# A change to a kernel

A Trainium2 kernel in raw Bass. Each change is traced through the code before it is run; then its result is given, and at the end why.

## The inputs

From the reference program:

~~~python
D_MODEL = 1024
BATCH = 1
SEQ = 512
DEPTH = 2
N_A_LAYERS = DEPTH // 2
N_B_LAYERS = DEPTH - N_A_LAYERS
GDN_HEADS = 8
GDN_DK = 128
GDN_DV = 128
D_QK = GDN_HEADS * GDN_DK
D_VA = GDN_HEADS * GDN_DV
GDN_CONV_CH = 2 * D_QK + D_VA
GDN_IN = 2 * D_QK + 2 * D_VA + 2 * GDN_HEADS
CONV_WIDTH = 4
CHUNK = 64
MLA_HEADS = 8
Q_LORA = 512
KV_LORA = 256
D_NOPE = 128
D_ROPE = 64
D_V = 128
ROPE_THETA = 10000.0
Q_BLOCK = 128
N_EXPERTS = 64
TOP_K = 8
N_GROUPS = 8
TOPK_GROUPS = 4
D_EXPERT = 256
D_SHARED = 256
ROUTED_SCALE = 2.5
EXPERT_BLOCK = 128
DN_ALPHA = (2 * DEPTH) ** 0.25
DN_BETA = (8 * DEPTH) ** -0.25
EPS = 1e-6
LN_EPS = 1e-5
F32 = jnp.float32
kernel_name = 'yoco_gdn_mla_moe_deepnorm'
~~~

The reference program's inputs, by name, type and shape:

~~~text
x: float32 [1, 512, 1024]
a_w_in: float32 [1, 1024, 4112]
a_conv_w: float32 [1, 4, 3072]
a_A_log: float32 [1, 8]
a_dt_bias: float32 [1, 8]
a_onorm_w: float32 [1, 128]
a_w_out: float32 [1, 1024, 1024]
b_w_dq: float32 [1, 1024, 512]
b_qnorm_w: float32 [1, 512]
b_w_uq: float32 [1, 512, 1536]
b_w_o: float32 [1, 1024, 1024]
kv_w_dkv: float32 [1024, 320]
kv_norm_w: float32 [256]
kv_w_ukv: float32 [256, 2048]
ln1_g: float32 [2, 1024]
ln1_b: float32 [2, 1024]
ln2_g: float32 [2, 1024]
ln2_b: float32 [2, 1024]
moe_w_router: float32 [2, 1024, 64]
moe_router_bias: float32 [2, 64]
moe_w_gate: float32 [2, 64, 1024, 256]
moe_w_up: float32 [2, 64, 1024, 256]
moe_w_down: float32 [2, 64, 256, 1024]
moe_ws_gate: float32 [2, 1024, 256]
moe_ws_up: float32 [2, 1024, 256]
moe_ws_down: float32 [2, 256, 1024]
~~~

## The kernel

This version passes the check below. Parts that the changes do not touch are left out, as marked.

~~~python
from contextlib import ExitStack
import numpy as np
import concourse.bass as bass
from concourse import mybir
F32 = mybir.dt.float32
F32R = mybir.dt.float32r
U32 = mybir.dt.uint32
I32 = mybir.dt.int32
ALU = mybir.AluOpType
ACT = mybir.ActivationFunctionType
AX = mybir.AxisListType
P = 128
T = 512
TT = T // P
D = 1024
KD = D // P
H = 8
HG = 4
# ... lines 19 to 28 left out
E = 64
GROUPS = 8
# ... lines 31 to 35 left out
HALF = UNIT // 2
# ... lines 37 to 42 stand in the diff
ROUTED_SCALE = 2.5
ALPHA = 4 ** 0.25
EPS = 1e-6
LN_EPS = 1e-5
# ... lines 47 to 53 stand in the diff
    same = i // CHUNK == j // CHUNK
    c = np.zeros((P, N_CONST, P), np.float32)
    c[:, C_ID] = i == j
# ... lines 57 to 67 stand in the diff
        m = (i >> (level + 1) == j >> (level + 1)) & ((i >> level) & 1 == 1) & ((j >> level) & 1 == 0)
        if level == 0:
            c[:, C_M0] = m
# ... lines 71 to 78 left out
        self.sem, self.base = sem, 0
def build(nc, a, out):
    ctx = ExitStack()
    with ctx:
        def sb(name, shape, dt=F32, scope=ctx):
            return scope.enter_context(nc.sbuf_tensor(name, shape, dt))
# ... lines 85 to 91 stand in the diff
        resid = sb("resid", [P, TT, D])
        hT = sb("hT", [P, KD, T])
        eps_col = sb("eps_col", [P, 2])
        ident = const[:, C_ID, :]
        def plane(i):
            return const[:, i, :]
        def planes(i, n=HG):
            return const[:, i:i + 1, :].to_broadcast([P, n, P])
# ... lines 100 to 104 left out
        def link(eng, name, ins):
            if name not in chains:
                chains[name] = sem(f"{name}_own_write")
            c = chains[name]
            c.base += 1
            ins.then_inc(c.sem, 1)
            eng.wait_ge(c.sem, c.base)
# ... lines 112 to 118 left out
        down_ready = sem("down_ready")
# ... lines 120 to 141 left out
        def tail_units(n, layer, w_out):
# ... lines 143 to 152 left out
            down = CH_DOWN * (1 + E) * layer + CH_DOWN
# ... lines 154 to 296 left out
        with nc.Block(name="gdn_projections") as block:
            @block.sync
            def _(sp):
                sp.dma_start(const[:, :, :], a["const"].rearrange("p (n q) -> p n q", q=P)).then_inc(const_in.sem, 16)
# ... lines 301 to 411 left out
            def _(v):
# ... lines 413 to 440 left out
                for c in range(N_QKV):
# ... lines 442 to 448 left out
                    for back in range(1, CONV):
# ... lines 450 to 452 left out
                        ins = nc.vector.scalar_tensor_tensor(out=y[:, back:T], in0=x[:, 0:T - back], scalar=w, in1=y[:, back:T], op0=ALU.mult, op1=ALU.add)
# ... lines 454 to 466 left out
        core = ExitStack()
# ... lines 468 to 476 left out
# ... lines 477 to 486 stand in the diff
# ... lines 487 to 738 left out
        small_in.base = SMALL_0
# ... lines 740 to 789 left out
# ... lines 790 to 803 stand in the diff
        def moe(layer):
            ln = ln2[layer]
            gain = sb(f"ln2_gain_{layer}", [P, D], scope=ln)
            bias = sb(f"ln2_bias_{layer}", [P, D], scope=ln)
            stats = sb(f"ln2_stats_{layer}", [P, TT, 16], scope=ln)
            mo = ExitStack()
            router_bias = sb(f"router_bias_{layer}", [P, E], scope=mo)
            scores = sb(f"scores_{layer}", [P, TT, E], scope=mo)
            biased = sb(f"biased_{layer}", [P, TT, E], scope=mo)
            picked = sb(f"picked_{layer}", [P, TT, E], scope=mo)
# ... lines 814 to 818 left out
            group_score = sb(f"group_score_{layer}", [P, TT, GROUPS], scope=mo)
            group_tmp = sb(f"group_tmp_{layer}", [P, TT, GROUPS], scope=mo)
            ahead = sb(f"ahead_{layer}", [P, TT, GROUPS, GROUPS], scope=mo)
# ... lines 822 to 838 stand in the diff
            gu_l = sb(f"gu_l_{layer}", [P, CH_GU, 2, CH // 2], F32R, scope=mo)
            down_h = sb(f"down_h_{layer}", [P, CH_DOWN, CH], F32R, scope=mo)
# ... lines 841 to 848 left out
            def item_units(r, i, shared):
                n0 = US if shared else U + 3 * r
                def arrived(eng, j):
                    n = n0 + j
                    eng.wait_ge(slot_loaded[n % RING].sem, LOADED * (n // RING + 1) + 2 * LOADED * i)
                return n0 % RING, (n0 + 2) % RING, arrived
            def gate_up_cols(slot, c0, width):
                j, c0 = divmod(c0, HALF)
# ... lines 857 to 870 stand in the diff
                for half in range(2):
                    if r >= 1:
                        pe.wait_ge(xgT_copied.sem, xgT_copied.base + 2 * r - 1 + half + 8 * i)
# ... lines 874 to 929 left out
            def pe_step(pe, r, i, last=False):
# ... lines 931 to 938 stand in the diff
                    pe_down(pe, TT - 1, 0, True)
                pe_hm_T(pe, r, i)
            def act_rows_T(act, r, i):
                for half in range(2):
                    act.wait_ge(xgT_ready.sem, xgT_ready.base + 2 * r + 1 + half + 8 * i)
# ... lines 944 to 946 left out
            def act_gu_hi(act, r, i, parts):
                gate_slot, _, arrived = item_units(r, i, False)
                for c in parts:
                    if c % 2 == 0:
                        arrived(act, c // 2)
                    if r >= 1:
                        act.wait_ge(gu_ready.sem, gu_ready.base + CH_GU * (TT + r - 1) + c + 1 + 4 * CH_GU * i)
                    nc.scalar.copy(gu_h[:, c, :, :], gate_up_cols(gate_slot, c * CH // 2, CH // 2)).then_inc(gu_hi.sem, 1)
# ... lines 955 to 961 left out
            def act_silu(act, r, i, shared=False):
                m = r if shared else TT + r
                act.wait_ge(gu_ready.sem, gu_ready.base + CH_GU * (m + 1) + 4 * CH_GU * i)
                if m >= 2:
                    act.wait_ge(hm_done.sem, hm_done.base + m - 1 + 4 * i)
                nc.scalar.activation(silu_g[:, m % 2, :], bank[m % 2][:, 0:FE], ACT.Silu).then_inc(silu2_done.sem, 1)
            def act_hm_T(act, r, i, shared=False):
                m = r if shared else TT + r
                act.wait_ge(hmT_ready.sem, hmT_ready.base + m + 1 + 4 * i)
                if m >= 2:
# ... lines 972 to 983 stand in the diff
            def act_step(act, r, i, last=False):
# ... lines 985 to 994 left out
                if r >= 1:
# ... lines 996 to 1019 stand in the diff
                if m >= 2:
                    v.wait_ge(hmT_ready.sem, hmT_ready.base + m - 1 + 4 * i)
                nc.vector.tensor_tensor(hm[:, m % 2, :].rearrange("p (j q) -> p q j", j=2), silu_g[:, m % 2, :].rearrange("p (q j) -> p q j", j=2),
                                            bank[m % 2][:, FE:2 * FE].rearrange("p (q j) -> p q j", j=2), ALU.mult).then_inc(hm_done.sem, 1)
# ... lines 1024 to 1042 left out
            def dve_sum(v, tt):
# ... lines 1044 to 1047 left out
                if tt >= 2:
                    v.wait_ge(sum_stored[tt % 2].sem, sum_stored[tt % 2].base + 16)
                for half in range(2):
                    c = slice(half * 512, half * 512 + 512)
# ... lines 1052 to 1062 stand in the diff
                if not last or r + 1 < E:
                    dve_gu_lo(v, r + 1, i, range(CH_GU - 1))
# ... lines 1065 to 1074 stand in the diff
                L = lambda ins: link(v, "dve", ins)
                tt_ = nc.vector.tensor_tensor
                v.wait_ge(bias_in.sem, bias_in.base + 16)
                v.wait_ge(scores_done.sem, scores_done.base + 1)
# ... lines 1079 to 1094 left out
                own = group_score[:, :, :].unsqueeze(3).to_broadcast([P, TT, GROUPS, GROUPS])
# ... lines 1096 to 1110 left out
                for tt in range(TT):
                    last = nc.vector.match_replace(out=picked[:, tt, :], in_to_replace=top8[:, tt, :], in_values=biased[:, tt, :], imm_value=1.1 * NEG)
# ... lines 1113 to 1133 stand in the diff
                if len(sizes) == 1:
# ... lines 1135 to 1140 left out
            def pool_down_lo(pool, r, i, shared=False):
                _, down_slot, _ = item_units(r, i, shared)
                s = 0 if shared else r + 1
# ... lines 1144 to 1156 stand in the diff
                pool.wait_ge(y_done.sem, y_done.base + r + 1 + 4 * i)
                bump(pool)
# ... lines 1159 to 1164 stand in the diff
                pool_rows(pool, r, i, move)
# ... lines 1166 to 1179 left out
            with nc.Block(name=f"moe{layer}") as block:
                @block.sync
                def _(sp):
# ... lines 1183 to 1189 stand in the diff
                    nxt[0] = U + 3 * E
# ... lines 1191 to 1207 left out
                def _(pe):
# ... lines 1209 to 1214 left out
                            last = nc.tensor.matmul(bank[2][:, tt * E:(tt + 1) * E], lhsT=hT[:, k, tt * P:(tt + 1) * P], rhs=w[:, k, :], start=k == 0, stop=k == KD - 1)
# ... lines 1216 to 1240 stand in the diff
                @block.scalar
                def _(act):
                    for tt in range(TT):
                        if tt >= 2:
                            act.wait_ge(rows_stored[tt % 2].sem, rows_stored[tt % 2].base + 16)
                            act.wait_ge(tr_ready.sem, tr_ready.base + 2 * (tt - 1))
                        nc.scalar.copy(y[tt % 2][:, :].rearrange("p (k q) -> p k q", k=KD), resid[:, tt, :].rearrange("p (q k) -> p k q", k=KD)).then_inc(perm_done.sem, 1)
# ... lines 1248 to 1251 left out
                    act.wait_ge(router_ready.sem, router_ready.base + 1)
# ... lines 1253 to 1331 stand in the diff
                @block.sync
                def _(sp):
                    weights = [a[w][layer].rearrange("e (p k) c -> e p (k c)", p=P) for w in ("moe_w_gate", "moe_w_up", "moe_w_down")]
                    def expert(n, e):
# ... lines 1336 to 1367 stand in the diff
                        last.then_inc(ov["rowsT"].sem, 1)
                        pe.wait_ge(ov["rowsT_copied"].sem, ov["rowsT_copied"].base + n + 1 + e)
                        pe.wait_ge(ov["weights"].sem, ov["weights"].base + 48 * (n + 1) + 48 * e)
# ... lines 1371 to 1377 stand in the diff
                        pe.wait_ge(ov["hmT_copied"].sem, ov["hmT_copied"].base + n + 1 + e)
                        for half in range(2):
                            for j in range(2):
# ... lines 1381 to 1387 stand in the diff
                        act.wait_ge(ov["rowsT"].sem, ov["rowsT"].base + n + 1 + e)
                        nc.scalar.copy(hT[:, 0:4, 0:P], heads(bank[2][:, :]))
                        nc.scalar.copy(hT[:, 4:8, 0:P], heads(bank[3][:, :])).then_inc(ov["rowsT_copied"].sem, 1)
                        act.wait_ge(ov["gate_up"].sem, ov["gate_up"].base + n + 1 + e)
# ... lines 1392 to 1416 stand in the diff
                w_dkv = sb("w_dkv", [P, KD, KV_LORA + D_ROPE], scope=ln)
            with nc.Block(name=f"moe_norm{layer}") as block:
                @block.sync
                def _(sp):
                    for tt in range(TT):
                        sp.dma_start(resid[:, tt, :], moe_sum[tt * P:(tt + 1) * P, :]).then_inc(x_in[tt].sem, 16)
# ... lines 1423 to 1502 left out
        with nc.Block(name="mla_projections") as block:
# ... lines 1504 to 1622 left out
            def _(v):
                def rotate(out1, out2, x1, x2, cos, sin, tmp1, tmp2, done):
                    tt_ = nc.vector.tensor_tensor
# ... lines 1626 to 1628 left out
                    ins = tt_(tmp2, x1, sin, ALU.mult)
# ... lines 1630 to 1678 left out
        probs = sb("probs", [P, 3, T], scope=att)
        probsT = sb("probsT", [P, 2, TT, P], scope=att)
# ... lines 1681 to 1695 stand in the diff
            @block.tensor
            def _(pe):
                def attend(n):
                    qt, h = divmod(n, H)
                    pe.wait_ge(pT_copied.sem, pT_copied.base + n + 1)
# ... lines 1701 to 1789 left out
~~~

## The check

Each version is built for the chip and then run in the instruction-level simulator with its race detector on. The run must end, and the outputs must be finite and agree with the reference within bounds. A version can fail by a data race, a semaphore race, a deadlock, NaN or inf, wrong values, a read of memory that it has not written, or a refusal by the build. The simulator fills memory that was never written with NaN and refuses most reads of bytes that still belong to an earlier tile. The race detector takes semaphore waits and drains, with what follows from them, as order. Queue order serves between TensorE's matmuls and transposes, except in the row-tile case below; on another engine it does not order a compute instruction's write after an earlier compute instruction's read, whatever the distance. It also counts as data races, when nothing orders them, two engines on one PSUM bank and 32-partition quadrant, reads included; two matmuls from different row tiles of one tiling mode into one bank and quadrant; and two Pool instructions in which different Q7 cores both read or both write the same 16 partitions, the cores being counted from each operand's start partition. A wait on an engine's compute instruction covers its earlier compute instructions. Most reads of SBUF or PSUM bytes last written under another tensor's name are refused, padding included.

## Change 1, to the kernel above

~~~diff
--- before.py
+++ after.py
@@ -37,6 +37,7 @@
 LOADED = 32
 CAP = P
 ROWS_MOVED = (64, 80, P)
+SLOTS = CAP // 2
 CH_GU = 4
 CH_DOWN = 2
 CH = 1024
@@ -47,7 +48,7 @@
 NEG = -3.0e38
 LEVELS = 6
 ATT_SCALE = QH ** -0.5
-(C_ID, C_CUM, C_INCL, C_AFTER, C_BEFORE, C_ONES, C_IOTA, C_CAUSAL, C_TOK, C_LOW, C_M0, C_MT) = range(12)
+(C_ID, C_CUM, C_INCL, C_AFTER, C_ONES, C_CAUSAL, C_TOK, C_LOW, C_M0, C_MT) = range(10)
 N_CONST = C_MT + LEVELS
 def constants():
     i, j = np.arange(P)[:, None], np.arange(P)[None, :]
@@ -57,11 +58,9 @@
     c[:, C_CUM] = same & (i <= j)
     c[:, C_INCL] = same & (i >= j)
     c[:, C_AFTER] = same & (i > j)
-    c[:, C_BEFORE] = i < j
     c[:, C_ONES] = 1
-    c[:, C_IOTA] = np.where(j < CAP, j, -1.0e6) + 0 * i
     c[:, C_CAUSAL] = np.where(j <= i, 0, NEG)
-    c[:, C_TOK, 0:TT] = np.arange(TT)[None, :] * P + i - T
+    c[:, C_TOK, 0:TT] = T - np.arange(TT)[None, :] * P - i
     g = np.arange(GROUPS)
     c[:, C_LOW, 0:GROUPS * GROUPS] = (g[None, :] < g[:, None]).reshape(1, -1)
     for level in range(LEVELS):
@@ -85,7 +84,7 @@
         def sem(name):
             return Count(ctx.enter_context(nc.semaphore(name)))
         bank = [ctx.enter_context(nc.psum_tensor(f"bank{i}", [P, 512], F32)) for i in range(8)]
-        h_rows = nc.dram_tensor("h_rows", (T, D), F32).ap()
+        h_rows = nc.dram_tensor("h_rows", (T, D + E), F32).ap()
         moe_sum = nc.dram_tensor("moe_sum", (T, D), F32).ap()
         const = sb("const", [P, N_CONST, P])
         ring = sb("ring", [P, RING, UNIT])
@@ -477,10 +476,10 @@
         ecol = sb("ecol", [P, 2, 2 * HG], scope=core)
         beta_eg = sb("beta_eg", [P, 2, HG], scope=core)
         core_sems = {n: sem(n) for n in (
-            "gates_ready", "gates_exp", "decay_arg", "decay_exp", "kk_ready", "lower_done", "lowT_ready", "lowT_copied",
+            "gates_ready", "gates_exp", "decay_arg", "kk_ready", "lower_done", "lowT_ready", "lowT_copied",
             "xy_done", "mask_done", "prod_ready", "prod_copied", "xy_ready", "ktok_ready", "k_scaled", "vq_scaled",
             "uw_ready", "uw_copied", "ws_ready", "vnew_done", "scan_ready", "state_decayed", "state_done", "o_copied")}
-        (gates_ready, gates_exp, decay_arg, decay_exp, kk_ready, lower_done, lowT_ready, lowT_copied,
+        (gates_ready, gates_exp, decay_arg, kk_ready, lower_done, lowT_ready, lowT_copied,
          xy_done, mask_done, prod_ready, prod_copied, xy_ready, ktok_ready, k_scaled, vq_scaled,
          uw_ready, uw_copied, ws_ready, vnew_done, scan_ready, state_decayed, state_done, o_copied) = core_sems.values()
         NS = 2 * TT
@@ -790,14 +789,14 @@
         tr_copied.base += 2 * TT
         gated.close()
         gdn.close()
-        names = ("perm_done", "scores_done", "sel_done", "rank_ready", "rank_done", "xg_cleared", "silu2_done", "hm_done",
-                 "hmT_ready", "hmT_copied", "sum_done", "rows_stored0", "rows_stored1", "onehot_done", "list_ready", "list_copied",
-                 "xgT_ready", "xgT_hi", "hmT_hi", "xgT_copied", "out_list_done", "y_done", "scattered", "pool_tick", "bias_in",
+        names = ("perm_done", "scores_done", "sel_done", "count_ready", "count_done", "xg_cleared", "silu2_done", "hm_done",
+                 "hmT_ready", "hmT_copied", "sum_done", "rows_stored0", "rows_stored1", "w_done", "w_stored", "token_done", "token_T", "lists_done",
+                 "slots_ready", "index_done", "gather_idx_done", "out_idx_done", "xgT_ready", "xgT_hi", "hmT_hi", "xgT_copied", "slot_w_done", "y_done", "scattered", "pool_tick", "bias_in",
                  "gathered0", "gathered1", "sum_stored0", "sum_stored1")
         m_ = {name: sem(name) for name in names}
-        (perm_done, scores_done, sel_done, rank_ready, rank_done, xg_cleared, silu2_done, hm_done,
-         hmT_ready, hmT_copied, sum_done, rows_stored0, rows_stored1, onehot_done, list_ready, list_copied,
-         xgT_ready, xgT_hi, hmT_hi, xgT_copied, out_list_done, y_done, scattered, pool_tick, bias_in,
+        (perm_done, scores_done, sel_done, count_ready, count_done, xg_cleared, silu2_done, hm_done,
+         hmT_ready, hmT_copied, sum_done, rows_stored0, rows_stored1, w_done, w_stored, token_done, token_T, lists_done,
+         slots_ready, index_done, gather_idx_done, out_idx_done, xgT_ready, xgT_hi, hmT_hi, xgT_copied, slot_w_done, y_done, scattered, pool_tick, bias_in,
          gathered0, gathered1, sum_stored0, sum_stored1) = m_.values()
         gathered, sum_stored, rows_stored = (gathered0, gathered1), (sum_stored0, sum_stored1), (rows_stored0, rows_stored1)
         LOOP = (E - 8) // 4
@@ -822,17 +821,20 @@
             ties = sb(f"ties_{layer}", [P, TT, GROUPS, GROUPS], scope=mo)
             top8 = sb(f"top8_{layer}", [P, TT, 8], scope=mo)
             w_sum = sb(f"w_sum_{layer}", [P, TT], scope=mo)
-            entry = sb(f"entry_{layer}", [P, TT, E, 2], scope=mo)
-            rank = sb(f"rank_{layer}", [P, TT, E], scope=mo)
+            slot_weight = sb(f"slot_weight_{layer}", [P, TT, E], scope=mo)
+            token_at = sb(f"token_at_{layer}", [P, 2, 2, E], scope=mo)
+            remaining = sb(f"remaining_{layer}", [P, 2, T // 2], scope=mo)
+            lists = sb(f"lists_{layer}", [P, SLOTS], scope=mo)
+            spread = sb(f"spread_{layer}", [P, SLOTS, 2], scope=mo)
+            counts2 = sb(f"counts2_{layer}", [P, 2, E], scope=mo)
             most = sb(f"most_{layer}", [P, 1], scope=mo)
             most_int = sb(f"most_int_{layer}", [P, 1], I32, scope=mo)
             counts = sb(f"counts_{layer}", [P, E], I32, scope=mo)
-            onehot = sb(f"onehot_{layer}", [P, 2, TT, P], scope=mo)
-            list_idx = sb(f"list_idx_{layer}", [P, 4], U32, scope=mo)
-            list_w = sb(f"list_w_{layer}", [P, 4], scope=mo)
+            index_all = sb(f"index_all_{layer}", [P, E], U32, scope=mo)
+            gather_idx = sb(f"gather_idx_{layer}", [P, 2], U32, scope=mo)
             out_idx = sb(f"out_idx_{layer}", [P, 2], U32, scope=mo)
-            out_w = sb(f"out_w_{layer}", [P, 2], scope=mo)
-            xg = [sb(f"xg{b}_{layer}", [P, D], scope=mo) for b in range(2)]
+            slot_w = sb(f"slot_w_{layer}", [P, 4], scope=mo)
+            xg = [sb(f"xg{b}_{layer}", [P, D + E], scope=mo) for b in range(2)]
             xgT_h = sb(f"xgT_h_{layer}", [P, 2, KD, P], F32R, scope=mo)
             xgT_l = sb(f"xgT_l_{layer}", [P, 2, KD, P], F32R, scope=mo)
             gu_h = sb(f"gu_h_{layer}", [P, CH_GU, 2, CH // 2], F32R, scope=mo)
@@ -857,14 +859,22 @@
                 return ring[:, slot + j, :].rearrange("p (g c) -> p g c", g=2)[:, :, c0:c0 + width]
             def bump(pool):
                 pool.sem_inc(pool_tick.sem, 1)
-            def pe_gather_list(pe, r, i):
-                pe.wait_ge(onehot_done.sem, onehot_done.base + r + 1 + 4 * i)
-                if r >= 1:
-                    pe.wait_ge(list_copied.sem, list_copied.base + r + 4 * i)
-                for tt in range(TT):
-                    last = nc.tensor.matmul(bank[5][:, 0:2], lhsT=onehot[:, r % 2, tt, :], rhs=entry[:, tt, bass.ds(r + 4 * i, 1), :].rearrange("p e c -> p (e c)"),
-                                            start=tt == 0, stop=tt == TT - 1)
-                last.then_inc(list_ready.sem, 1)
+            def pe_tokens_T(pe):
+                pe.wait_ge(token_done.sem, token_done.base + 1)
+                for j in range(2):
+                    last = nc.tensor.transpose(bank[5][:, j * P:(j + 1) * P], token_at[:, j, :, :].rearrange("p h e -> p (h e)"), ident)
+                last.then_inc(token_T.sem, 1)
+            def pe_counts(pe):
+                pe.wait_ge(sel_done.sem, sel_done.base + 1)
+                for h in range(2):
+                    for j in range(2):
+                        last = nc.tensor.matmul(bank[3][:, h * E:(h + 1) * E], lhsT=plane(C_ONES), rhs=picked[:, 2 * h + j, :], start=j == 0, stop=j == 1)
+                last.then_inc(count_ready.sem, 1)
+            def pe_slots(pe, lists_wait, done):
+                lists_wait(pe)
+                for h in range(2):
+                    last = nc.tensor.matmul(bank[5][:, T // 2:T // 2 + E], lhsT=spread[:, :, :].rearrange("p s h -> p (s h)"), rhs=const[:, C_ID, h * E:(h + 1) * E], start=h == 0, stop=h == 1)
+                last.then_inc(done.sem, 1)
             def pe_rows_T(pe, r, i):
                 g = gathered[r % 2]
                 pe.wait_ge(g.sem, g.base + 16 * (r // 2 + 1) + 32 * i)
@@ -931,8 +941,6 @@
                 if not last or r + 1 < E:
                     pe_rows_T(pe, r + 1, i)
                 pe_gate_up(pe, r, i)
-                if not last or r + 3 < E:
-                    pe_gather_list(pe, r + 3, i)
                 if r >= 1:
                     pe_down(pe, r - 1, i)
                 else:
@@ -972,12 +980,12 @@
                     act.wait_ge(down_ready.sem, down_ready.base + m - 1 + 4 * i)
                 nc.scalar.copy(hmT_h[:, m % 2, :, :], heads(bank[4][:, 0:2 * P])).then_inc(hmT_hi.sem, 1)
             def act_result(act, r, i):
-                act.wait_ge(out_list_done.sem, out_list_done.base + r + 1 + 4 * i)
+                act.wait_ge(slot_w_done.sem, slot_w_done.base + r + 1 + 4 * i)
                 act.wait_ge(down_ready.sem, down_ready.base + TT + r + 1 + 4 * i)
                 if r < 2:
                     act.wait_ge(sum_stored[r % 2].sem, sum_stored[r % 2].base + 32)
-                nc.scalar.activation(y[r % 2][:, 0:512], bank[6][:, :], ACT.Copy, scale=out_w[:, r % 2:r % 2 + 1])
-                nc.scalar.activation(y[r % 2][:, 512:1024], bank[7][:, :], ACT.Copy, scale=out_w[:, r % 2:r % 2 + 1]).then_inc(y_done.sem, 1)
+                nc.scalar.activation(y[r % 2][:, 0:512], bank[6][:, :], ACT.Copy, scale=slot_w[:, r % 4:r % 4 + 1])
+                nc.scalar.activation(y[r % 2][:, 512:1024], bank[7][:, :], ACT.Copy, scale=slot_w[:, r % 4:r % 4 + 1]).then_inc(y_done.sem, 1)
             def act_store_sum(act, tt):
                 act.wait_ge(sum_done.sem, sum_done.base + tt + 1)
                 act.dma_start(moe_sum[tt * P:(tt + 1) * P, :], y[tt % 2][:, :]).then_inc(sum_stored[tt % 2].sem, 16)
@@ -996,24 +1004,21 @@
                     act_result(act, r - 1, i)
                 else:
                     act_store_sum(act, TT - 1)
-            def dve_onehot(v, r, i):
-                if r >= 2:
-                    v.wait_ge(list_ready.sem, list_ready.base + r - 1 + 4 * i)
-                nc.vector.tensor_tensor(onehot[:, r % 2, :, :], planes(C_IOTA, TT), rank[:, :, bass.ds(r + 4 * i, 1)].to_broadcast([P, TT, P]), ALU.is_equal).then_inc(onehot_done.sem, 1)
-            def dve_list(v, r, i):
-                v.wait_ge(list_ready.sem, list_ready.base + r + 1 + 4 * i)
+            def dve_slot_w(v, r, i):
+                g = gathered[r % 2]
+                v.wait_ge(g.sem, g.base + 16 * (r // 2 + 1) + 32 * i)
                 if r >= 4:
-                    v.wait_ge(gathered[r % 2].sem, gathered[r % 2].base + 16 * (r // 2 - 1) + 32 * i)
-                    v.wait_ge(out_list_done.sem, out_list_done.base + r - 3 + 4 * i)
-                nc.vector.tensor_single_scalar(list_idx[:, r % 4:r % 4 + 1], bank[5][:, 0:1], float(T), ALU.add)
-                nc.vector.tensor_copy(list_w[:, r % 4:r % 4 + 1], bank[5][:, 1:2]).then_inc(list_copied.sem, 1)
-            def dve_out_list(v, r, i):
-                v.wait_ge(list_copied.sem, list_copied.base + r + 1 + 4 * i)
-                if r >= 2:
-                    v.wait_ge(y_done.sem, y_done.base + r - 1 + 4 * i)
-                    v.wait_ge(scattered.sem, scattered.base + 16 * (r - 1) + 64 * i)
-                nc.vector.tensor_copy(out_idx[:, r % 2:r % 2 + 1], list_idx[:, r % 4:r % 4 + 1])
-                nc.vector.tensor_copy(out_w[:, r % 2:r % 2 + 1], list_w[:, r % 4:r % 4 + 1]).then_inc(out_list_done.sem, 1)
+                    v.wait_ge(y_done.sem, y_done.base + r - 3 + 4 * i)
+                nc.vector.tensor_copy(slot_w[:, r % 4:r % 4 + 1], xg[r % 2][:, bass.ds(D + r + 4 * i, 1)]).then_inc(slot_w_done.sem, 1)
+            def dve_extract(v, first, rounds, own):
+                for n in range(first, first + rounds):
+                    own(nc.vector.max(lists[:, 8 * n:8 * n + 8], remaining[:, n % 2, :]))
+                    own(nc.vector.match_replace(out=remaining[:, (n + 1) % 2, :], in_to_replace=lists[:, 8 * n:8 * n + 8], in_values=remaining[:, n % 2, :], imm_value=0.0))
+            def dve_spread(v, done):
+                nc.vector.tensor_copy(spread[0:E, :, 0], lists[0:E, :])
+                nc.vector.tensor_copy(spread[E:P, :, 1], lists[E:P, :]).then_inc(done.sem, 1)
+            def dve_index(v, done):
+                nc.vector.tensor_scalar(index_all[:, :], bank[5][:, T // 2:T // 2 + E], -1.0, float(T), ALU.mult, ALU.add).then_inc(done.sem, 1)
             def dve_product(v, r, i, shared=False):
                 m = r if shared else TT + r
                 v.wait_ge(silu2_done.sem, silu2_done.base + m + 1 + 4 * i)
@@ -1052,11 +1057,10 @@
                     ins = nc.vector.scalar_tensor_tensor(out=y[tt % 2][:, c], in0=resid[:, tt, c], scalar=ALPHA, in1=bank[6 + half][:, :], op0=ALU.mult, op1=ALU.add)
                 ins.then_inc(sum_done.sem, 1)
             def dve_step(v, r, i, last=False):
-                if not last or r + 3 < E:
-                    dve_onehot(v, r + 3, i)
                 if r >= 1:
                     dve_down_lo(v, r - 1, i)
                 if not last or r + 1 < E:
+                    dve_slot_w(v, r + 1, i)
                     dve_rows_T(v, r + 1, i)
                 if r >= 1:
                     dve_hm_T(v, r - 1, i)
@@ -1065,10 +1069,6 @@
                 dve_product(v, r, i)
                 if not last or r + 1 < E:
                     dve_gu_lo(v, r + 1, i, [CH_GU - 1])
-                if r >= 1:
-                    dve_out_list(v, r - 1, i)
-                if not last or r + 3 < E:
-                    dve_list(v, r + 3, i)
                 if r == 0:
                     dve_sum(v, TT - 1)
             def dve_route(v):
@@ -1113,21 +1113,21 @@
                 L(last)
                 tt_(picked[:, :, :], picked[:, :, :], biased[:, :, :], ALU.not_equal).then_inc(sel_done.sem, 1)
                 v.wait_ge(sel_done.sem, sel_done.base + 1)
+                tt_(token_at[:, :, :, :], picked[:, :, :].rearrange("p (h j) e -> p j h e", h=2), const[:, C_TOK, 0:TT].rearrange("p (h j) -> p j h", h=2).unsqueeze(3).to_broadcast([P, 2, 2, E]), ALU.mult).then_inc(token_done.sem, 1)
                 L(tt_(biased[:, :, :], scores[:, :, :], picked[:, :, :], ALU.mult))
                 L(nc.vector.tensor_reduce(w_sum[:, :], biased[:, :, :], AX.X, ALU.add))
                 L(nc.vector.tensor_single_scalar(w_sum[:, :], w_sum[:, :], 1e-20, ALU.add))
                 L(nc.vector.reciprocal(w_sum[:, :], w_sum[:, :]))
                 L(nc.vector.tensor_single_scalar(w_sum[:, :], w_sum[:, :], ROUTED_SCALE, ALU.mult))
-                tt_(entry[:, :, :, 1], biased[:, :, :], w_sum[:, :].unsqueeze(2).to_broadcast([P, TT, E]), ALU.mult)
-                L(nc.vector.tensor_copy(entry[:, :, :, 0], const[:, C_TOK, 0:TT].unsqueeze(2).to_broadcast([P, TT, E])))
-            def dve_rank(v):
+                tt_(slot_weight[:, :, :], biased[:, :, :], w_sum[:, :].unsqueeze(2).to_broadcast([P, TT, E]), ALU.mult).then_inc(w_done.sem, 1)
+            def dve_counts(v):
                 L = lambda ins: link(v, "dve", ins)
-                v.wait_ge(rank_ready.sem, rank_ready.base + 1)
-                L(nc.vector.scalar_tensor_tensor(out=rank[:, :, :], in0=bank[3][:, 0:TT * E].rearrange("p (t e) -> p t e", e=E), scalar=1.0, in1=picked[:, :, :], op0=ALU.add, op1=ALU.mult))
-                L(nc.vector.tensor_single_scalar(rank[:, :, :], rank[:, :, :], -1.0, ALU.add))
-                nc.vector.tensor_copy(counts[:, :], bank[3][:, TT * E:TT * E + E])
-                L(nc.vector.reduce_max(most[:, :], bank[3][:, TT * E:TT * E + E], AX.X))
-                nc.vector.tensor_copy(most_int[:, :], most[:, :]).then_inc(rank_done.sem, 1)
+                v.wait_ge(count_ready.sem, count_ready.base + 1)
+                L(nc.vector.tensor_copy(counts2[:, :, :], bank[3][:, 0:2 * E].rearrange("p (h e) -> p h e", h=2)))
+                L(nc.vector.tensor_tensor(counts2[:, 0, :], counts2[:, 0, :], counts2[:, 1, :], ALU.max))
+                nc.vector.tensor_single_scalar(counts[:, :], counts2[:, 0, :], 2.0, ALU.mult)
+                L(nc.vector.reduce_max(most[:, :], counts2[:, 0, :], AX.X))
+                nc.vector.tensor_copy(most_int[:, :], most[:, :]).then_inc(count_done.sem, 1)
             def pool_rows(pool, r, i, move, sizes=ROWS_MOVED, tokens=None):
                 if tokens is None:
                     tokens = pool.value_load(counts[0:1, bass.ds(r + 4 * i, 1)])
@@ -1144,13 +1144,18 @@
                 pool.wait_ge(down_hi.sem, down_hi.base + CH_DOWN * (s + 1) + 4 * CH_DOWN * i)
                 nc.gpsimd.tensor_tensor(down_l[:, 1, :], ring[:, down_slot, CH:2 * CH], down_h[:, 1, :].bitcast(F32), ALU.subtract).then_inc(down_lo.sem, 1)
             def pool_gather(pool, r, i):
-                pool.wait_ge(list_copied.sem, list_copied.base + r + 1 + 4 * i)
-                bump(pool)
                 if r >= 2:
                     pool.wait_ge(xgT_ready.sem, xgT_ready.base + 2 * r - 2 + 8 * i)
                     bump(pool)
+                    pool.wait_ge(slot_w_done.sem, slot_w_done.base + r - 1 + 4 * i)
+                    bump(pool)
+                    pool.wait_ge(gathered[r % 2].sem, gathered[r % 2].base + 16 * (r // 2) + 32 * i)
+                    bump(pool)
+                nc.gpsimd.tensor_copy(gather_idx[:, r % 2:r % 2 + 1], index_all[:, bass.ds(r + 4 * i, 1)]).then_inc(gather_idx_done.sem, 1)
+                pool.wait_ge(gather_idx_done.sem, gather_idx_done.base + r + 1 + 4 * i)
+                bump(pool)
                 def move(n):
-                    pool.indirect_dma_start(out=xg[r % 2][0:n, :], out_offset=None, in_=h_rows, in_offset=bass.IndirectOffsetOnAxis(ap=list_idx[0:n, r % 4:r % 4 + 1], axis=0),
+                    pool.indirect_dma_start(out=xg[r % 2][0:n, :], out_offset=None, in_=h_rows, in_offset=bass.IndirectOffsetOnAxis(ap=gather_idx[0:n, r % 2:r % 2 + 1], axis=0),
                                                    bounds_check=T - 1, oob_is_err=False).then_inc(gathered[r % 2].sem, 16)
                 pool_rows(pool, r, i, move)
             def pool_scatter(pool, r, i):
@@ -1159,6 +1164,13 @@
                 if r >= 1:
                     pool.wait_ge(scattered.sem, scattered.base + 16 * r + 64 * i)
                     bump(pool)
+                if r == 0:
+                    for c in sum_stored:
+                        pool.wait_ge(c.sem, c.base + 32)
+                        bump(pool)
+                nc.gpsimd.tensor_copy(out_idx[:, r % 2:r % 2 + 1], index_all[:, bass.ds(r + 4 * i, 1)]).then_inc(out_idx_done.sem, 1)
+                pool.wait_ge(out_idx_done.sem, out_idx_done.base + r + 1 + 4 * i)
+                bump(pool)
                 def move(n):
                     pool.indirect_dma_start(out=moe_sum, out_offset=bass.IndirectOffsetOnAxis(ap=out_idx[0:n, r % 2:r % 2 + 1], axis=0), in_=y[r % 2][0:n, :], in_offset=None,
                                                    bounds_check=T - 1, oob_is_err=False, compute_op=ALU.add).then_inc(scattered.sem, 16)
@@ -1183,7 +1195,7 @@
                     sp.dma_start(router_bias[:, :], a["moe_router_bias"][layer].partition_broadcast(P)).then_inc(bias_in.sem, 16)
                     for tt in range(TT):
                         sp.wait_ge(perm_done.sem, perm_done.base + tt + 1)
-                        sp.dma_start(h_rows[tt * P:(tt + 1) * P, :], y[tt % 2][:, :]).then_inc(rows_stored[tt % 2].sem, 16)
+                        sp.dma_start(h_rows[tt * P:(tt + 1) * P, 0:D], y[tt % 2][:, :]).then_inc(rows_stored[tt % 2].sem, 16)
                     sp.dma_start(gain[:, :], a["ln2_g"][layer].partition_broadcast(P)).then_inc(small_in.sem, 16)
                     sp.dma_start(bias[:, :], a["ln2_b"][layer].partition_broadcast(P)).then_inc(small_in.sem, 16)
                     load_units(sp, nxt[0], U)
@@ -1216,25 +1228,18 @@
                     last.then_inc(router_ready.sem, 1)
                     pe_gate_up(pe, 0, 0, True)
                     for tt in range(TT):
-                        if tt == 2:
-                            pe.wait_ge(sel_done.sem, sel_done.base + 1)
-                            for t in range(TT):
-                                for s in range(t + 1):
-                                    nc.tensor.matmul(bank[3][:, t * E:(t + 1) * E], lhsT=plane(C_BEFORE if s == t else C_ONES), rhs=picked[:, s, :], start=s == 0, stop=s == t)
-                            for s in range(TT):
-                                last = nc.tensor.matmul(bank[3][:, TT * E:TT * E + E], lhsT=plane(C_ONES), rhs=picked[:, s, :], start=s == 0, stop=s == TT - 1)
-                            last.then_inc(rank_ready.sem, 1)
                         if tt + 1 < TT:
                             pe_gate_up(pe, tt + 1, 0, True)
-                        if tt == 2:
-                            pe_gather_list(pe, 0, 0)
-                            pe_gather_list(pe, 1, 0)
+                        if tt == 0:
+                            pe_tokens_T(pe)
+                        elif tt == 1:
+                            pe_counts(pe)
+                        elif tt == 2:
+                            pe_slots(pe, lambda pe: pe.wait_ge(lists_done.sem, lists_done.base + 1), slots_ready)
                         pe_hm_T(pe, tt, 0, True)
                         if tt >= 1:
                             pe_down(pe, tt - 1, 0, True)
-                        if tt == 2:
-                            pe_gather_list(pe, 2, 0)
-                    pe.wait_ge(rank_done.sem, rank_done.base + 1)
+                    pe.wait_ge(count_done.sem, count_done.base + 1)
                     pe_rows_T(pe, 0, 0)
                     steps(pe, pe_step)
                     pe_down(pe, E - 1, 0)
@@ -1253,79 +1258,88 @@
                     nc.scalar.activation(scores[:, :, :], bank[2][:, 0:TT * E].rearrange("p (t e) -> p t e", e=E), ACT.Sigmoid).then_inc(scores_done.sem, 1)
                     for tt in range(TT):
                         act_silu(act, tt, 0, True)
+                        if tt == 1:
+                            act.wait_ge(w_done.sem, w_done.base + 1)
+                            act.dma_start(h_rows[:, D:D + E].rearrange("(t p) e -> p t e", p=P), slot_weight[:, :, :]).then_inc(w_stored.sem, 16)
                         act_hm_T(act, tt, 0, True)
+                        if tt == 1:
+                            act_gu_hi(act, 0, 0, range(CH_GU))
                         if tt >= 1:
                             act_store_sum(act, tt - 1)
-                        if tt == 2:
-                            act_gu_hi(act, 0, 0, range(CH_GU))
                     act_rows_T(act, 0, 0)
                     steps(act, act_step)
                     act_hm_T(act, E - 1, 0)
                     act_result(act, E - 1, 0)
                 @block.vector
                 def _(v):
+                    nc.vector.memset(spread[:, :, :], 0.0).then_inc(xg_cleared.sem, 1)
                     for b in range(2):
                         nc.vector.memset(xg[b][:, :], 0.0).then_inc(xg_cleared.sem, 1)
                     dve_down_lo(v, 0, 0, True)
                     dve_route(v)
+                    own = lambda ins: link(v, "dve", ins)
                     for tt in range(TT):
-                        if tt == 2:
-                            dve_rank(v)
-                            dve_onehot(v, 0, 0)
-                            dve_onehot(v, 1, 0)
                         dve_product(v, tt, 0, True)
-                        if tt == 2:
-                            dve_list(v, 0, 0)
-                            dve_onehot(v, 2, 0)
-                            dve_list(v, 1, 0)
+                        if tt == 0:
+                            v.wait_ge(token_T.sem, token_T.base + 1)
+                            own(nc.vector.tensor_copy(remaining[:, 0, :], bank[5][:, 0:T // 2]))
                         dve_hm_T(v, tt, 0, True)
+                        if tt == 0:
+                            dve_extract(v, 0, 4, own)
+                        elif tt == 1:
+                            dve_extract(v, 4, 4, own)
+                            dve_spread(v, lists_done)
+                            dve_counts(v)
+                        elif tt == 2:
+                            v.wait_ge(slots_ready.sem, slots_ready.base + 1)
+                            dve_index(v, index_done)
                         if tt >= 1:
                             dve_sum(v, tt - 1)
                         if tt == 2:
-                            dve_list(v, 2, 0)
                             dve_gu_lo(v, 0, 0, range(CH_GU))
+                    dve_slot_w(v, 0, 0)
                     dve_rows_T(v, 0, 0)
                     steps(v, dve_step)
                     dve_down_lo(v, E - 1, 0)
                     dve_hm_T(v, E - 1, 0)
-                    dve_out_list(v, E - 1, 0)
                 @block.gpsimd
                 def _(pool):
                     pool_down_lo(pool, 0, 0, True)
-                    pool.wait_ge(xg_cleared.sem, xg_cleared.base + 2)
+                    pool.wait_ge(xg_cleared.sem, xg_cleared.base + 3)
+                    bump(pool)
+                    pool.wait_ge(w_stored.sem, w_stored.base + 16)
                     bump(pool)
                     for c in rows_stored:
                         pool.wait_ge(c.sem, c.base + 32)
                         bump(pool)
-                    pool.wait_ge(rank_done.sem, rank_done.base + 1)
+                    pool.wait_ge(index_done.sem, index_done.base + 1)
+                    bump(pool)
+                    pool.wait_ge(count_done.sem, count_done.base + 1)
                     for r in range(3):
                         pool_gather(pool, r, 0)
-                    for c in sum_stored:
-                        pool.wait_ge(c.sem, c.base + 32)
-                        bump(pool)
                     steps(pool, pool_step)
                     pool_scatter(pool, E - 1, 0)
                     pool.wait_ge(scattered.sem, scattered.base + 16 * E)
-            for c, n in ((perm_done, TT), (scores_done, 1), (sel_done, 1), (rank_ready, 1), (rank_done, 1), (xg_cleared, 2), (silu2_done, TT + E),
-                         (hm_done, TT + E), (hmT_ready, TT + E), (hmT_copied, TT + E), (sum_done, TT), (rows_stored0, 32), (rows_stored1, 32), (onehot_done, E),
-                         (list_ready, E), (list_copied, E), (xgT_ready, 2 * E), (xgT_copied, 2 * E), (out_list_done, E), (y_done, E),
+            for c, n in ((perm_done, TT), (scores_done, 1), (sel_done, 1), (count_ready, 1), (count_done, 1), (xg_cleared, 3), (silu2_done, TT + E),
+                         (hm_done, TT + E), (hmT_ready, TT + E), (hmT_copied, TT + E), (sum_done, TT), (rows_stored0, 32), (rows_stored1, 32), (w_done, 1), (w_stored, 16),
+                         (token_done, 1), (token_T, 1), (lists_done, 1), (slots_ready, 1), (index_done, 1), (gather_idx_done, E), (out_idx_done, E), (xgT_ready, 2 * E), (xgT_copied, 2 * E), (slot_w_done, E), (y_done, E),
                          (scattered, 16 * E), (bias_in, 16), (gathered0, 8 * E), (gathered1, 8 * E), (sum_stored0, 32), (sum_stored1, 32),
                          (gu_ready, CH_GU * (TT + E)), (down_ready, TT + E), (gu_hi, CH_GU * E), (gu_lo, CH_GU * E), (down_hi, CH_DOWN * (1 + E)), (down_lo, CH_DOWN * (1 + E)),
                          (xgT_hi, 2 * E), (hmT_hi, TT + E), (router_ready, 1), (tr_ready, 2 * TT), (tr_copied, 2 * TT)):
                 c.base += n
             if layer == 0:
                 ov = {name: sem(f"over_{name}") for name in (
-                    "onehot", "list", "index", "gathered", "rowsT", "rowsT_copied", "gate_up", "silu", "product", "hmT", "hmT_copied", "down", "result", "added")}
+                    "own", "lists", "slots", "index", "column", "gathered", "slot_w", "rowsT", "rowsT_copied", "gate_up", "silu", "product", "hmT", "hmT_copied", "down", "result", "added")}
             else:
-                ov = {"onehot": onehot_done, "list": list_ready, "index": list_copied, "gathered": gathered0, "rowsT": xgT_ready, "rowsT_copied": xgT_copied,
+                ov = {"own": sel_done, "lists": lists_done, "slots": slots_ready, "index": index_done, "column": gather_idx_done, "gathered": gathered0, "slot_w": slot_w_done, "rowsT": xgT_ready, "rowsT_copied": xgT_copied,
                       "gate_up": gu_ready, "silu": silu2_done, "product": hm_done, "hmT": hmT_ready, "hmT_copied": hmT_copied, "down": down_ready,
                       "result": y_done, "added": scattered}
             ov["free"], ov["weights"] = sem(f"over_free{layer}"), sem(f"over_weights{layer}")
             def over_passes(eng, before_pass, expert):
                 most_tokens = eng.value_load(most_int[0:1, 0:1])
                 for p in range(1, T // CAP):
-                    with eng.If(most_tokens > CAP * p):
-                        before_pass()
+                    with eng.If(most_tokens > SLOTS * p):
+                        before_pass(p)
                         with eng.Fori(0, E) as e:
                             expert(E * (p - 1), e)
             with nc.Block(name=f"moe_overflow{layer}") as block:
@@ -1336,32 +1350,30 @@
                         sp.wait_ge(ov["free"].sem, ov["free"].base + n + 1 + e)
                         for j in range(3):
                             sp.dma_start(ring[:, j, :], weights[j][bass.ds(e, 1), :, :].rearrange("e p c -> (e p) c")).then_inc(ov["weights"].sem, 16)
-                    over_passes(sp, lambda: None, expert)
+                    over_passes(sp, lambda p: None, expert)
                 @block.vector
                 def _(v):
-                    own = [0]
-                    def next_ranks():
-                        nc.vector.tensor_single_scalar(rank[:, :, :], rank[:, :, :], -float(CAP), ALU.add).then_inc(ov["product"].sem, 1)
-                        own[0] += 1
-                        v.wait_ge(ov["product"].sem, ov["product"].base + E * (own[0] - 1) + own[0])
+                    steps_done = [0]
+                    def own(ins):
+                        steps_done[0] += 1
+                        ins.then_inc(ov["own"].sem, 1)
+                        v.wait_ge(ov["own"].sem, ov["own"].base + steps_done[0])
+                    def next_lists(p):
+                        v.wait_ge(ov["free"].sem, ov["free"].base + E * (p - 1) + 1)
+                        dve_extract(v, 0, SLOTS // 8, own)
+                        dve_spread(v, ov["lists"])
+                        v.wait_ge(ov["slots"].sem, ov["slots"].base + p)
+                        dve_index(v, ov["index"])
                     def expert(n, e):
-                        v.wait_ge(ov["free"].sem, ov["free"].base + n + 1 + e)
-                        nc.vector.tensor_tensor(onehot[:, 0, :, :], planes(C_IOTA, TT), rank[:, :, bass.ds(e, 1)].to_broadcast([P, TT, P]), ALU.is_equal).then_inc(ov["onehot"].sem, 1)
-                        v.wait_ge(ov["list"].sem, ov["list"].base + n + 1 + e)
-                        nc.vector.tensor_single_scalar(list_idx[:, 0:1], bank[5][:, 0:1], float(T), ALU.add)
-                        nc.vector.tensor_copy(list_w[:, 0:1], bank[5][:, 1:2]).then_inc(ov["index"].sem, 1)
+                        v.wait_ge(ov["gathered"].sem, ov["gathered"].base + 16 * (n + 1) + 16 * e)
+                        nc.vector.tensor_copy(slot_w[:, 0:1], xg[0][:, bass.ds(D + e, 1)]).then_inc(ov["slot_w"].sem, 1)
                         v.wait_ge(ov["silu"].sem, ov["silu"].base + n + 1 + e)
                         nc.vector.tensor_tensor(hm[:, 0, :].rearrange("p (j q) -> p q j", j=2), silu_g[:, 0, :].rearrange("p (q j) -> p q j", j=2),
                                                     bank[0][:, FE:2 * FE].rearrange("p (q j) -> p q j", j=2), ALU.mult).then_inc(ov["product"].sem, 1)
-                    over_passes(v, next_ranks, expert)
+                    over_passes(v, next_lists, expert)
                 @block.tensor
                 def _(pe):
                     def expert(n, e):
-                        passes = n // E + 1
-                        pe.wait_ge(ov["onehot"].sem, ov["onehot"].base + n + 1 + e)
-                        for tt in range(TT):
-                            last = nc.tensor.matmul(bank[5][:, 0:2], lhsT=onehot[:, 0, tt, :], rhs=entry[:, tt, bass.ds(e, 1), :].rearrange("p e c -> p (e c)"), start=tt == 0, stop=tt == TT - 1)
-                        last.then_inc(ov["list"].sem, 1)
                         pe.wait_ge(ov["gathered"].sem, ov["gathered"].base + 16 * (n + 1) + 16 * e)
                         for k in range(KD):
                             last = nc.tensor.transpose(bank[2 + k // 4][:, k % 4 * P:(k % 4 + 1) * P], xg[0][:, k * P:(k + 1) * P], ident)
@@ -1371,7 +1383,7 @@
                         for k in range(KD):
                             last = nc.tensor.matmul(bank[0][:, :], lhsT=hT[:, k, 0:P], rhs=ring[:, 0:2, k * FE:(k + 1) * FE], start=k == 0, stop=k == KD - 1)
                         last.then_inc(ov["gate_up"].sem, 1)
-                        pe.wait_ge(ov["product"].sem, ov["product"].base + n + 1 + passes + e)
+                        pe.wait_ge(ov["product"].sem, ov["product"].base + n + 1 + e)
                         for j in range(2):
                             last = nc.tensor.transpose(bank[4][:, j * P:(j + 1) * P], hm[:, 0, j * P:(j + 1) * P], ident)
                         last.then_inc(ov["hmT"].sem, 1)
@@ -1381,7 +1393,7 @@
                                 c = j * D + half * 512
                                 last = nc.tensor.matmul(bank[6 + half][:, :], lhsT=hT[:, j, P:2 * P], rhs=ring[:, 2, c:c + 512], start=j == 0, stop=j == 1)
                         last.then_inc(ov["down"].sem, 1)
-                    over_passes(pe, lambda: None, expert)
+                    over_passes(pe, lambda p: pe_slots(pe, lambda pe: pe.wait_ge(ov["lists"].sem, ov["lists"].base + p), ov["slots"]), expert)
                 @block.scalar
                 def _(act):
                     def expert(n, e):
@@ -1392,25 +1404,27 @@
                         nc.scalar.activation(silu_g[:, 0, :], bank[0][:, 0:FE], ACT.Silu).then_inc(ov["silu"].sem, 1)
                         act.wait_ge(ov["hmT"].sem, ov["hmT"].base + n + 1 + e)
                         nc.scalar.copy(hT[:, 0:2, P:2 * P], heads(bank[4][:, 0:2 * P])).then_inc(ov["hmT_copied"].sem, 1)
+                        act.wait_ge(ov["slot_w"].sem, ov["slot_w"].base + n + 1 + e)
                         act.wait_ge(ov["down"].sem, ov["down"].base + n + 1 + e)
-                        nc.scalar.activation(y[0][:, 0:512], bank[6][:, :], ACT.Copy, scale=list_w[:, 0:1])
-                        nc.scalar.activation(y[0][:, 512:1024], bank[7][:, :], ACT.Copy, scale=list_w[:, 0:1]).then_inc(ov["result"].sem, 1)
-                    over_passes(act, lambda: None, expert)
+                        nc.scalar.activation(y[0][:, 0:512], bank[6][:, :], ACT.Copy, scale=slot_w[:, 0:1])
+                        nc.scalar.activation(y[0][:, 512:1024], bank[7][:, :], ACT.Copy, scale=slot_w[:, 0:1]).then_inc(ov["result"].sem, 1)
+                    over_passes(act, lambda p: None, expert)
                 @block.gpsimd
                 def _(pool):
                     pool.sem_inc(ov["free"].sem, 1)
                     def expert(n, e):
-                        pool.wait_ge(ov["index"].sem, ov["index"].base + n + 1 + e)
+                        nc.gpsimd.tensor_copy(gather_idx[:, 0:1], index_all[:, bass.ds(e, 1)]).then_inc(ov["column"].sem, 1)
+                        pool.wait_ge(ov["column"].sem, ov["column"].base + n + 1 + e)
                         bump(pool)
-                        pool.indirect_dma_start(out=xg[0][:, :], out_offset=None, in_=h_rows, in_offset=bass.IndirectOffsetOnAxis(ap=list_idx[:, 0:1], axis=0),
+                        pool.indirect_dma_start(out=xg[0][:, :], out_offset=None, in_=h_rows, in_offset=bass.IndirectOffsetOnAxis(ap=gather_idx[:, 0:1], axis=0),
                                                        bounds_check=T - 1, oob_is_err=False).then_inc(ov["gathered"].sem, 16)
                         pool.wait_ge(ov["result"].sem, ov["result"].base + n + 1 + e)
                         bump(pool)
-                        pool.indirect_dma_start(out=moe_sum, out_offset=bass.IndirectOffsetOnAxis(ap=list_idx[:, 0:1], axis=0), in_=y[0][:, :], in_offset=None,
+                        pool.indirect_dma_start(out=moe_sum, out_offset=bass.IndirectOffsetOnAxis(ap=gather_idx[:, 0:1], axis=0), in_=y[0][:, :], in_offset=None,
                                                        bounds_check=T - 1, oob_is_err=False, compute_op=ALU.add).then_inc(ov["added"].sem, 16)
                         pool.wait_ge(ov["added"].sem, ov["added"].base + 16 * (n + 1) + 16 * e)
                         pool.sem_inc(ov["free"].sem, 1)
-                    over_passes(pool, lambda: None, expert)
+                    over_passes(pool, lambda p: pool.wait_ge(ov["index"].sem, ov["index"].base + p), expert)
             mo.close()
             if layer == 0:
                 nonlocal w_dkv
@@ -1681,15 +1695,17 @@
         peak = sb("peak", [P, 3], scope=att)
         total = sb("total", [P, 3], scope=att)
         attended = sb("attended", [P, H, T], scope=att)
-        s_ready = sem("s_ready")
-        s_masked = sem("s_masked")
-        peak_done = sem("peak_done")
-        exp_done = sem("exp_done")
-        p_done = sem("p_done")
-        pT_ready = sem("pT_ready")
-        pT_copied = sem("pT_copied")
-        pv_ready = sem("pv_ready")
-        pv_copied = sem("pv_copied")
+        for c in (gates_ready, gates_exp, kk_ready, lower_done, lowT_ready, lowT_copied, ktok_ready, k_scaled, vq_scaled):
+            c.base += NS
+        s_ready = gates_ready
+        s_masked = gates_exp
+        peak_done = kk_ready
+        exp_done = lower_done
+        p_done = lowT_ready
+        pT_ready = lowT_copied
+        pT_copied = ktok_ready
+        pv_ready = k_scaled
+        pv_copied = vq_scaled
         NA = TT * H
         s_bank = (bank[0], bank[1], bank[6])
         with nc.Block(name="mla_attention") as block:
~~~

### Trace

1. Inventory, in diff order.
 - SLOTS = 64. Planes C_BEFORE and C_IOTA go; C_TOK becomes T - token.
 - h_rows widens to D + E columns. decay_exp goes, and the moe semaphores are renamed.
 - Tiles entry, rank, onehot, list_* and out_w go. slot_weight, token_at, remaining, lists, spread, counts2, index_all, gather_idx and slot_w come; xg widens.
 - PE: pe_tokens_T and pe_slots on bank 5, pe_counts on bank 3. DVE: dve_slot_w, dve_extract, dve_spread, dve_index, dve_counts. Pool copies index columns itself. ACT stores slot_weight, and its gu_hi moves to tt == 1.
 - Overflow passes are rebuilt. Attention reuses nine core semaphores.

2. Values of the lists. `token_at` is [p, j, h, e] = picked[2h+j] * (T - (2h+j)*128 - p). The transpose of plane j puts (h, e) on partitions and token p at bank 5 column j*128 + p. Partition 0 holds expert 0, tokens 0..255, as 512..257 or zero; partition 64 holds the same expert, tokens 256..511, as 256..1. All nonzero values are distinct and exact in fp32. match_replace of a listed zero writes zero, so duplicates do no harm.

3. Extraction trips. n=0: max reads remaining[0] into lists[0:8], match_replace writes remaining[1]. n=3 writes remaining[0]; n=7 writes remaining[0]. The first call ends at n=3, the second begins at 4 and reads remaining[0]. An overflow pass begins again at n=0 with remaining[0], which is where n=7 left it. Every instruction goes through `own`, an increment and a wait, so each read follows its write.

4. pe_slots: out[(s h'), e] = spread[e, s, h'] + spread[64+e, s, h']. spread[0:E,:,1] and spread[E:P,:,0] were set by the memset and never rewritten. Slot 2s is first-half entry s, slot 2s+1 second-half. Index is -v + 512; an empty slot gives 512, above bounds T-1, and is skipped. Memset before copy on DVE: many linked waits lie between. The copy on partitions 64.. has input and output starting in the same quadrant.

5. Counts. counts = 2*max(half counts), which covers the last used interleaved row. Passes run if most > 64, 128, 192, and four passes of 64 cover 256 tokens per half. counts2 has links after each write; count_done covers the counts write before it.

6. Weights. `tt_(slot_weight...)` increments w_done; ACT waits w_done, then its DMA puts [p,t,e] at rows t*128+p, columns D..D+63. SP stores columns 0..D-1, disjoint bytes. Pool waits w_stored 16 and both rows_stored 32 before any gather, so all 1088 columns are written. xg is memset over its full width, so rows skipped by bounds stay finite and their scatter is skipped too.

7. Could the start-up order deadlock? PE: gate_up 0, gate_up 1, tokens_T, hm_T 0, gate_up 2, counts, hm_T 1, down 0, gate_up 3, slots, hm_T 2. DVE: route gives token_done before product 0, then waits token_T, then hm_T 0 and extract. At tt=1: product, hm_T 1, extract, lists_done, counts (count_ready came before hm_T 1), sum 0. At tt=2: product, hm_T 2, slots_ready, which PE issues before hm_T 2. No cycle appears.

8. act_gu_hi(0) now precedes store_sum 0. It waits only for ring units U and U+1. `2 * LOADED * i` for 12 units per i gives RING = 6, so those slots' previous units precede the shared expert's three. The release lines are left out; nothing printed makes them depend on ACT's later work. DVE's sum 0 does not need ACT past hm_T 1.

9. Banks. Bank 5: the DVE copy of columns 0:256 is linked before lists_done, which PE awaits before slots. Bank 3: DVE reads it before count_done, and PE waits count_done before rows_T 0. The two count groups are consecutive, each complete before the next start. Per the Trainium skill's PSUM page a start clears bits, not data, so group h=0 keeps its result.

10. Ring of gathers. r=2: xgT_ready 2, slot_w_done 1, gathered0 16: all uses of xg[0] and of gather_idx column 0 by gather 0 are over. Middle r=11, i=4 (expert 27): xgT_ready 20+32 = 52 = 2*26, slot_w_done 10+16 = 26, gathered1 80+128 = 208 = 16*13, which are the odd gathers 1..25. Column copy, then a wait on gather_idx_done r+1: the GPSIMD page's demand for a wait between dependent Pool work is met.

11. slot_w: r writes slot r%4 after y_done r-3, meaning result r-4 has ended. ACT reads after slot_w_done r+1. DVE step r writes slot r+1 after y(r-3), given at ACT step r-2: no cycle. Gather r+3 awaits slot_w(r+1), done in DVE step r ahead of rows_T(r+1).

12. Scatter. sum_stored waits moved from before the steps to r == 0 of the scatter. Both reach 32 once ACT's step 0 stores tile 3; the moe_sum adds begin only after. out_idx is rewritten after scattered 16*r, so its previous readers have finished.

13. Overflow. p=1: DVE waits free 1, extracts, spreads, lists 1; PE slots 1; DVE index 1; Pool waits index 1. Expert e=0: column 1, gathered 16, slot_w 1, product 1, result 1, added 16, free 2. p=2: DVE waits free 65, i.e. all 64 experts over, before index_all is rewritten. Product has no extra increments now, and PE's wait is n+1+e. own reaches 16 per pass. ACT reads slot_w before result, which precedes the next gather. In layer 1 each alias has its base raised by the tuple.

14. Space. Removed: 2048+1024+4096+40 bytes and two const planes, 1024. Added: 1024+1024+2048+256+512+512+256+8+16+512 = 6168. Smaller. Semaphores: moe +6, overflow +3, core -1, attention -9: net -1.

15. Attention aliases: base += NS = 8 for nine core semaphores. It is right if the core raises each once per step; those lines are left out. The printed attention wait uses `.base`. The names chosen are once-per-step stages, and nothing printed contradicts them. No printed remaining line uses decay_exp, C_IOTA or C_BEFORE.

16. Weighing. No fault was found. The riskiest new access is Pool's gather into xg[r%2] beside DVE's weight read, closed by `slot_w_done.base + r - 1`. The remaining doubt is the NS base in left-out core lines. The forecast is a pass.

Verdict before the run: it passes the check (chance of passing: 83 in 100).

### Result

The version failed with a data race.

~~~text
RaceCondition: Single-core race (core 0)
WRITE(y0_0) without proper synchronization with prior op READ(y0_0) that updates scattered to 16, but this WRITE only waited on scattered >= 0. The prior op is SDMA packets on SWDGE queue 0 (qPoolDynamic) engines 0,1,2,3,4,5,6,7,8,9,10,11,12,13,14,15 (#5 on engine 0).
Prior Instruction I-6584 :  PL DMACopy out=[dt.float32@moe_sum_set:[[1024, 512], [1, 1024]]] in=[dt.float32@y0_0_set:[[1024, 64], [1, 1024]], dt.uint32@out_idx_0_set:[[2, 64], [1, 1]], R[Pool_val_511_6582]] queue=qPoolDynamic mode=Copy oob_is_err=False cce_op=AluOpType.add single_packet=False ant_dge_precooked=False  update:S[scattered]+=16
Current Instruction I-5575 : ACT Activation wait:S[down_ready]>=7 out=[dt.float32@y0_0_set:[[1024, 128], [1, 512]]] in=[dt.float32@bank6_set:[[512, 128], [1, 512]], 0, dt.float32@slot_w_0_set+2:[[4, 128], [1, 1]], 0] func=ActivationFunctionType.Copy 
~~~

## Trying a fix

The current instruction is ACT's first activation of `act_result` at r = 2: its wait is `down_ready` >= 7 = TT + r + 1, and it rewrites `y[0]`. The prior one is Pool's scatter 0, whose DMA still reads 64 rows of `y[0]` and raises `scattered` to 16. Deleted `dve_out_list` waited `scattered.base + 16 * (r - 1) + 64 * i` before raising `out_list_done`, so ACT inherited the order. The new `slot_w_done` wait replaces it, but `dve_slot_w` waits only on `gathered` and `y_done`; `y_done` tells that ACT wrote, not that the scatter read. ACT has to wait for scatter r-2, that is 16 * (r - 1), before rewriting the buffer. `act_result` is the place, since it owns the write; `dve_slot_w` runs ahead and need not wait. The overflow needs nothing: its next gather follows `added`.

~~~diff
--- before.py
+++ after.py
@@ -985,4 +985,6 @@
                 if r < 2:
                     act.wait_ge(sum_stored[r % 2].sem, sum_stored[r % 2].base + 32)
+                else:
+                    act.wait_ge(scattered.sem, scattered.base + 16 * (r - 1) + 64 * i)
                 nc.scalar.activation(y[r % 2][:, 0:512], bank[6][:, :], ACT.Copy, scale=slot_w[:, r % 4:r % 4 + 1])
                 nc.scalar.activation(y[r % 2][:, 512:1024], bank[7][:, :], ACT.Copy, scale=slot_w[:, r % 4:r % 4 + 1]).then_inc(y_done.sem, 1)
~~~

At r = 2 ACT now waits for `scattered` 16, at r = 3 for 32, the counts that the deleted DVE wait used, loop term included. Scatter r-1 itself waits for 16 * (r - 1), so its uncounted increment is ordered. Scatter r-2 needs only `y_done` r-1, which ACT has given, so no cycle appears in printed lines. No space or semaphore is added. A fault hidden behind this one, such as the NS bases in attention, is the main risk. Chance of passing: 86 in 100.

The patched version passed the check.

The run confirms the cause, and the patch cures the fault; the patched version was not run on a chip. It restores the order that ACT had through DVE, so no part of the change is given up. "Scatter r-2 needs only `y_done` r-1" is false: scatter 0 also waits for both `sum_stored`, and a later one for `scattered` and every one for `out_idx_done`.

## Why change 1 failed

The Trainium skill's page on DMA gives the rule: only the full completion increment tells that a DMA is over. An engine's write over a DMA's source must be ordered after it; the issue of the DMA proves nothing.

Before the change these lines were protected at second hand, by DVE's wait on `scattered` behind `out_list_done`. Of Pool's indirect DMAs, the new `slot_w_done` wait at r = 2 shows only that gathers 0 to 2 into `xg` have landed, and Pool issues those before any scatter.

A chip would be exposed too, because a late DMA read would add expert 2's rows at expert 0's tokens. How often that happens was not run.

The trace in hindsight. Steps 11 and 12 miss it. Step 11 treats the new `slot_w_done` as protecting `slot_w` only. Step 12 asks only who still reads `out_idx` and checks the first use of `moe_sum`. Neither asks who still reads `y[r % 2]` when `act_result` writes it from r = 2 on. The r < 2 branch, which waits on `sum_stored`, covers only the first two writes.

The deleted lines of `dve_out_list` showed the answer, but the waits that went with them were never listed.

Step 16 then named the gather into `xg[r%2]` as the riskiest access and left doubt only on the `NS` base. The unguarded access was the ACT write to `y`. The byte sum, the semaphore count and the middle trip at r = 11, i = 4 recount correctly, and the patched version passed with the `NS` bases as they stood.

To carry over. When a change deletes a helper whose completion semaphore another engine waits on, list every wait inside that helper and find, for each buffer the waiting engine overwrites, what now orders that write after the buffer's earlier readers, DMAs included. Here that buffer was `y`, double-buffered between ACT and the scatter.
